# A change to a kernel

A Trainium2 kernel in Tile. Each change is traced through the code before it is run; then its result is given, and at the end why.

## The inputs

From the reference program:

~~~python
D_MODEL = 1024
BATCH = 1
SEQ = 512
DEPTH = 2
GRID_W = 64
CTX_LEN = 256
EPS = 1e-6
CONV_DIM = 512
CONV_WIDTH = 31
MLSTM_HEADS = 4
MLSTM_QK = 64
MLSTM_V = 128
MLSTM_CHUNK = 64
AB_SIZES = (CONV_DIM, CONV_DIM, MLSTM_HEADS * MLSTM_QK, MLSTM_HEADS * MLSTM_QK,
            MLSTM_HEADS * MLSTM_V, MLSTM_HEADS * MLSTM_V, 4 * MLSTM_HEADS)
AB_IN = sum(AB_SIZES)
AB_OUT = CONV_DIM + MLSTM_HEADS * MLSTM_V
MLA_HEADS = 16
MLA_Q_LORA = 512
MLA_KV_LORA = 256
MLA_NOPE = 64
MLA_ROPE = 32
MLA_V = 64
MLA_QK = MLA_NOPE + MLA_ROPE
MLA_IN = MLA_Q_LORA + MLA_KV_LORA + MLA_ROPE
ROPE_BASE = 10000.0
ATTN_BLOCK = 128
FFN_DIM = 2816
FFN_CONV_WIDTH = 3
DA_HEADS = 4
DA_HEAD_DIM = 64
DA_V_DIM = 2 * DA_HEAD_DIM
DA_QK = 2 * DA_HEADS * DA_HEAD_DIM
DA_WIDTH = DA_HEADS * DA_V_DIM
DIL_GROUPS = ((128, 1), (512, 4), (2048, 16))
DB_HEADS = 8
DB_HEAD_DIM = 64
DB_WIDTH = DB_HEADS * DB_HEAD_DIM
N_BRANCH = 2
FFN_HIDDEN = -(-8 * D_MODEL // (3 * 256)) * 256
Q_BLOCK = 128
def setup_inputs(seed=0):
    out = dict(first_inputs(seed))
    for name, value in second_inputs(seed + 1).items():
        if name != "x":
            out[name + "_2"] = value
    return out
def setup_inputs(seed=0):
    import zlib
    import numpy as np
    out = dict(_drawn_inputs(seed))
    spreads = {}
    factors = {'ab_ln_b': 4.162,
     'mla_q_norm': 8.0,
     'mla_q_gain': 8.0,
     'mla_k_gain': 8.0,
     'ffn_conv_b': 4.343}
    for name, (base, spread) in spreads.items():
        noise = np.random.default_rng([zlib.crc32(name.encode()), seed]).standard_normal(out[name].shape)
        drawn = base * np.exp(spread * noise) if base else spread * noise
        out[name] = jnp.asarray(drawn.astype(out[name].dtype))
    for name, factor in factors.items():
        out[name] = (out[name] * factor).astype(out[name].dtype)
    return out
~~~

## The kernel

This version passes the check below. Parts that the changes do not touch are left out, as marked.

~~~python
import math
from contextlib import ExitStack, contextmanager
from itertools import chain
import numpy as np
import concourse.bass as bass
import concourse.tile as tile
import concourse.bacc as bacc
from concourse import mybir
from concourse.bass_utils import run_bass_kernel_spmd
F32 = mybir.dt.float32
F32R = mybir.dt.float32r
AF = mybir.ActivationFunctionType
ALU = mybir.AluOpType
AX = mybir.AxisListType
PSUM = bass.MemoryType.PSUM
P = 128
D = 1024
KD = 8
T = 512
TC = 256
TA = T + TC
EPS = 1e-6
# ... lines 23 to 109 left out
def host(inputs):
# ... lines 111 to 161 left out
    for l in range(2):
        for n, up, dn in (("f", "ffn_w_in", "ffn_w_out"), ("s", "w_gate_up_2", "w_down_2")):
# ... lines 164 to 169 left out
            for kt in PARTS:
                out.append(_chunks(wd[k0 * P : (k0 + kt) * P], kt, 256).reshape(-1))
# ... lines 172 to 177 left out
    hp = np.concatenate([np.arange(64), 64 + rp])
    wq = g["mla_w_uq"][0].reshape(512, 16, 96)[:, :, hp].reshape(512, 4, 384)
# ... lines 180 to 183 left out
    for l in range(2):
# ... lines 185 to 188 left out
        qs = []
        for gi in range(3):
            b = 1536 * (gi + 1)
            qs.append(w[:, b : b + 512].reshape(D, 4, P))
            qs.append(w[:, b + 512 : b + 1024].reshape(D, 4, P))
            vs.append(w[:, b + 1024 : b + 1536])
        a[f"d_v{l}"] = _chunks(np.concatenate(vs, 1), 2, 512)
        a[f"l_qk{l}"] = _chunks(np.stack(qs, 2).reshape(D, 3072), 8, P)
        gt = w[:, 6144:].reshape(D, 2, 8, P).transpose(0, 2, 1, 3).reshape(D, 2048)
        a[f"d_gt{l}"] = _chunks(gt, 8, P)
        a[f"d_wab{l}"] = _chunks(np.concatenate([g["w_a_2"][l], g["w_b_2"][l]], 0), 8, P)
        a[f"d_wo{l}"] = _chunks(g["w_out_2"][l], 8, P)
    return a
class Prog:
    def __init__(self, tc, I, dbg=None):
# ... lines 204 to 210 stand in the diff
        return self.par_t[:rows, o + lo : o + (w if hi is None else hi)]
    def con(self, n):
        o, w = _CON[n]
        return self.con_t[:, o : o + w]
    def dump(self, name, aps):
        if self.dbg is None or name not in self.dbg:
            return
        for i, ap in enumerate(aps):
# ... lines 219 to 222 left out
    def small(self, shape, name, dtype=F32):
        self.cnt += 1
        return self.sm.tile(shape, dtype, name=f"{name}_{self.cnt}", tag=name)
    def ps(self, tag="mm"):
        self.cnt += 1
        return self.psp.tile([P, 512], F32, name=f"ps_{tag}_{self.cnt}", tag=tag)
    def tl(self, pool, shape, tag, dtype=F32, bufs=None):
        self.cnt += 1
        return pool.tile(shape, dtype, name=f"{tag}_{self.cnt}", tag=tag, bufs=bufs)
    def raw(self, src, n=WC, pool=None):
# ... lines 233 to 235 left out
    def weights(self, src, n=WC, lo=None):
# ... lines 237 to 239 left out
        self.nc.scalar.copy(h[:, :n], r[:, :n])
        (lo or self.nc.vector).tensor_tensor(l[:, :n], r[:, :n], h[:, :n].bitcast(F32), ALU.subtract)
        return h, l
    def split(self, *a, **k):
        self.split_g(*a, **k)()
    def split_g(self, hi, lo, src, scale=None, bias=None):
        nc = self.nc
        if bias is not None:
            nc.scalar.activation(hi, src, AF.Identity, bias=bias)
            return lambda: nc.vector.scalar_tensor_tensor(lo, src, bias, hi.bitcast(F32), ALU.add, ALU.subtract)
        if scale is not None:
            nc.scalar.activation(hi, src, AF.Copy, scale=scale)
            return lambda: nc.vector.scalar_tensor_tensor(lo, src, scale, hi.bitcast(F32), ALU.mult, ALU.subtract)
        nc.scalar.copy(hi, src)
        return lambda: nc.vector.tensor_tensor(lo, src, hi.bitcast(F32), ALU.subtract)
    def pin(self, ins):
        if self.pinned:
            self.tc.keep_in_program_order(ins)
        return ins
    def by_parts(self, parts, units, cost, make, factor, loop):
        left, each = iter(()), 0
        self.pinned = True
        for a, b in parts:
            t, at = 0, self.LOOP
            for u in units:
                t += cost(a, b) / 2400
                while at + each / 2 < t + 0.4 and next(left, 0) != 0:
                    at += each
                make(u, a, b)
                at = max(at, t + 0.4) + each / 3
            next(left, None)
            R = factor(a, b)
            for _ in left:
                pass
            left, each = loop(R, a, b), (b - a) * 1.13 / 256
        for _ in left:
            pass
        self.pinned = False
    LOOP = 4.0
    def mm3(self, out, a, b, first, last):
        mm = self.nc.tensor.matmul
        mm(out, a[0], b[0], start=first, stop=False)
# ... lines 282 to 290 stand in the diff
            self.run_t += x.shape[-1]
# ... lines 292 to 303 stand in the diff
        n = len(wts)
        for k, (wh, wl, c) in enumerate(wts):
            xh, xl = rhs[k]
            for (w, x, f, s) in (
                (wh, xh, k == 0, False), (wh, xl, False, False), (wl, xh, False, k == n - 1)
            ):
                for o, (lo, hi) in zip(outs, segs):
# ... lines 311 to 314 left out
    def fmk_g(self, src, rhs, segs, tag="mm", every=0):
        wh, wl = self.weights(src)
        return (yield from self.fm_g([(wh, wl, P * k) for k in range(KD)], rhs, segs, P, tag, every))
    @staticmethod
    def whole(g):
        while True:
            try:
                next(g)
            except StopIteration as e:
                return e.value
    def fm(self, *a, **k):
        return self.whole(self.fm_g(*a, **k))
# ... lines 327 to 333 stand in the diff
            for o, lhs in zip(outs, lhss):
                ah, al = lhs[k]
                mm(o[:, :n], ah, wh[:, ws], start=(k == 0), stop=False)
                mm(o[:, :n], ah, wl[:, ws], start=False, stop=False)
                mm(o[:, :n], al, wh[:, ws], start=False, stop=(k == len(wts) - 1))
        return outs
    def rstd(self, blocks, dim, eps, name, more=None):
        nc = self.nc
        n = len(blocks)
        st = self.ps("st")
        for i, b in enumerate(blocks):
# ... lines 345 to 353 left out
    def rstd_of(self, ss, n, dim, eps, name):
        nc = self.nc
        v = self.small([P, n], "rv_" + name)
        self.pin(nc.vector.tensor_scalar(v, ss, 1.0 / dim, eps, ALU.mult, ALU.add))
        r = self.small([P, n], "rs_" + name)
        self.pin(nc.gpsimd.tensor_tensor(r, v, self.nhalf[:, :n], ALU.pow))
        return r
    def over(self, cols, out, mat="I"):
        for i, c in enumerate(cols):
# ... lines 363 to 380 left out
    def factor(self, S, a, b):
        cols = [(i * P, i * P + P) for i in range((b - a) // P)]
        r = self.rstd([S[0][:, a + i : a + j] for i, j in cols], D, EPS, "x2", [S[1][:, i:j] for i, j in cols])
        one = self.last_mm
        R = self.ps("st")
        self.over([r[:, i : i + 1] for i in range(len(cols))], R)
        self.pins, self.run_t = [(self.PIN[0], one), (self.PIN[1], self.last_mm)], 0
# ... lines 388 to 394 left out
        nc.scalar.activation(th, cs, AF.Tanh, scale=0.5)
# ... lines 396 to 400 left out
    def ada_first(self, d, pool, mp):
        nc = self.nc
        ps = self.ps("ad")
# ... lines 404 to 411 left out
        nc.scalar.copy(row, ps[:, :256])
# ... lines 413 to 422 left out
    def ada(self, layer, ch):
        nc = self.nc
        ps = self.ps("ad")
# ... lines 426 to 437 left out
        nc.scalar.copy(row, ps)
# ... lines 439 to 445 left out
            mod[:, 4 * ch : 4 * ch + 4, :], mp[:, :8].rearrange("p (j i) -> p j i", i=2),
            self.par(f"ada_b{layer}", 4 * ch, 4 * ch + 4).unsqueeze(2).to_broadcast([P, 4, 2]), ALU.add,
        )
        if ch in (2, 3, 8, 9):
            nc.vector.tensor_scalar_add(mod[:, 4 * ch : 4 * ch + 4, :], mod[:, 4 * ch : 4 * ch + 4, :], 1.0)
# ... lines 451 to 461 stand in the diff
    def side(self, n=1):
        for _ in range(n):
            next(self.side_work, None)
    def m(self, layer, s, d, i):
        return self.mod[layer][:, 8 * s + d, i : i + 1]
    def first(self):
        nc, tc, I = self.nc, self.tc, self.I
        mm = nc.tensor.matmul
        hs = self.h_tiles(TA)
        with tc.tile_pool(name="n0", bufs=2) as tp, tc.tile_pool(name="raw0", bufs=self.RAW0) as rp:
            self.load_x()
            nc.sync.dma_start(self.con_t, I["con"])
            acc = [self.tl(tp, [P, TA], "sqacc") for _ in range(2)]
# ... lines 475 to 482 left out
            R = [self.ps("st") for _ in range(2)]
# ... lines 484 to 488 left out
            lat = [self.ps(t) for t in ("mm", "mm", "ml")]
            ctx = [self.ps("ml") for _ in range(2)]
            outs = [(lat[0], ctx[0][:, :TC]), (lat[1], ctx[1][:, :TC]), (lat[2],), (ctx[0][:, TC:],)]
            def product(k, u, segs):
                wh, wl, m = ws[min(u, 2)]
                w = slice(m * k, m * k + m)
                xh, xl = hs[k]
                for wt, x, f, e in ((wh, xh, k == 0, False), (wh, xl, False, False), (wl, xh, False, k == KD - 1)):
                    for o, (a, b) in zip(outs[u], segs):
                        mm(o[:m, : b - a], wt[:, w], x[:, a:b], start=f, stop=e)
            for k in range(KD):
# ... lines 500 to 502 left out
                for (a, b), i in zip(self.SEG, (0, 1)):
# ... lines 504 to 506 left out
                    self.split(hs[k][0][:, a:b], hs[k][1][:, a:b], t[:, a:b], bias=self.m(0, 0, k, i))
# ... lines 508 to 513 left out
    def turn(self, layer, s, hs, acc, tile):
        return layer, s, hs, [acc, None], tile, TA - acc.shape[1]
# ... lines 516 to 535 left out
    def staged(self, srcs, rhs, ctx=False):
        mm = self.mm
# ... lines 538 to 551 left out
        first = [self.ps() for _ in srcs[:2]]
# ... lines 553 to 559 left out
    def mixer0(self, hs, made):
        nc, tc, I = self.nc, self.tc, self.I
        SEG = self.SEG
        with tc.tile_pool(name="m0a", bufs=1) as mp, tc.tile_pool(name="m0t", bufs=2) as tp:
            def pair():
# ... lines 565 to 576 left out
            def work():
                for j in range(4):
                    accs.append((yield from self.conv_g(mp, j, hs, cw, None if j else made)))
                yield
                for j in range(4):
                    if j == self.NORM:
                        yield from self.conv_norm(mp, accs, mixc)
                    t = pair()
                    o = yield from self.fmk_g(I["ab_fm"][12 + j], hs, SEG, every=2)
                    for q, u in zip(o, t):
                        nc.scalar.activation(u, q[:, : u.shape[1]], AF.Tanh, scale=0.5)
                    th.append(t)
                    yield
# ... lines 590 to 615 left out
            for j in range(4):
                hl = [self.tl(self.hp, [P, TA], "h", F32R) for _ in range(2)]
# ... lines 618 to 652 left out
        for _ in range(n):
# ... lines 654 to 696 left out
    def conv_norm(self, mp, accs, mix):
# ... lines 698 to 707 left out
            l, c = self.ps("st"), self.ps("st")
# ... lines 709 to 711 left out
        st = self.ps("st")
# ... lines 713 to 716 left out
        R = both(mu)
# ... lines 718 to 731 left out
        R = both(self.rstd([q[:, o : o + P] for o in offs], 512, EPS, "c6"))
# ... lines 733 to 737 left out
        for j in range(4):
# ... lines 739 to 746 left out
            hl = [self.tl(mp, [P, TA], tag, F32R, bufs=n) for _ in range(2)]
# ... lines 748 to 750 left out
    def gates0(self, mp, tp, G16):
        nc = self.nc
        pt = self.ps("st")
        for tb in range(6):
            nc.tensor.transpose(pt[:, 16 * tb : 16 * tb + 16], G16[:, tb * P : tb * P + P], self.con("I")[:16, :16])
# ... lines 756 to 765 left out
        nc.scalar.activation(e, e, AF.Exp, scale=-1.0)
# ... lines 767 to 778 left out
        for dst, src in ((LI, lambda tb, d: gt[:, tb, d, 0, :]), (LF, lambda tb, d: f[:, tb, d, :])):
            nc.gpsimd.memset(dst, 0.0)
            for a, b, s0 in ((0, TC, 0), (TC, TA, 2)):
                o = self.ps("st")
                for i in range((b - a) // P):
                    sb = s0 + i
                    nc.tensor.matmul(o[0:4, i * P : i * P + P], src(sb, 0), self.con("I"), start=True, stop=True)
# ... lines 786 to 799 left out
        for xi, src in enumerate((LI, LF, F_)):
            o = self.ps("st")
            for sb in range(6):
                nc.tensor.transpose(o[:, 36 * sb : 36 * sb + 36], src[:, sb * P : sb * P + P], self.con("I")[:36, :36])
            nc.scalar.copy(T3[:, xi].rearrange("p t c -> p (t c)"), o[:, :216])
        o = self.ps("st")
# ... lines 806 to 821 left out
    def mlstm(self, tp, q, k_, v1, gate, th):
# ... lines 823 to 827 left out
                l, c = self.ps("st"), self.ps("st")
# ... lines 829 to 838 left out
        for h in range(4):
# ... lines 840 to 843 left out
            for ib in range(6):
                o = ib * P
                qi = qc[:, o : o + P] if ib < 2 else ql[:, o - TC : o - TC + P]
# ... lines 847 to 881 left out
                if ib == 3 and h < 3:
                    nxt = spread(h + 1)
# ... lines 884 to 901 left out
            def end(h=h, hs=hs, ss=ss):
                rs = self.rstd_of(ss, 6, 128, EPS, "l6")
# ... lines 904 to 906 left out
                for (a, b), t in zip(self.SEG, th[h]):
                    pt = self.ps("st")
                    for i in range((b - a) // P):
                        nc.tensor.transpose(pt[:, i * P : i * P + P], hs[:, a // P + i, :], self.con("I"))
                    nc.vector.scalar_tensor_tensor(t, t, 1.0, pt[:, : b - a], ALU.add, ALU.mult)
        end()
    def conv_ffn(self, layer, hs, ctx, begin, sq, loop=None):
        nc, tc, I = self.nc, self.tc, self.I
        segs = self.SEG if ctx else self.SEG[:1]
        lo = 0 if ctx else TC
        W = TA - lo
        up = I[f"fup{layer}"]
        with tc.tile_pool(name=f"f{layer}", bufs=1) as fp:
# ... lines 920 to 924 left out
            first = self.staged([up[i] for i in range(3)], hs, ctx)
# ... lines 926 to 961 left out
        src = self.I[f"fdn{layer}"][off + m2 * P * n : off + (m2 + 1) * P * n].rearrange("(p c) -> p c", p=P)
        return self.weights(src, n)
    def ffn_pair(self, fp, layer, j, og, ov, segs, lo, W):
# ... lines 965 to 975 left out
        nc.scalar.activation(t, y, AF.Square, scale=math.sqrt(0.044715))
        nc.vector.scalar_tensor_tensor(t, t, 1.0, y, ALU.add, ALU.mult)
        nc.scalar.activation(t, t, AF.Tanh, scale=GELU_C)
# ... lines 979 to 982 left out
        hl = (self.tl(fp, [P, W], "hid", F32R, bufs=16), self.tl(fp, [P, W], "hid", F32R, bufs=16))
        self.split(hl[0], hl[1], t)
        return hl
    def ffn_down(self, layer, hid, w, m2, segs, lo, after=None):
# ... lines 987 to 1001 left out
    def mixer1a(self, mp, hs):
        nc, tc, I = self.nc, self.tc, self.I
        SEG = self.SEG
        if True:
# ... lines 1006 to 1009 left out
            with tc.tile_pool(name="m1t", bufs=2) as tp, self.psums(5, 3):
# ... lines 1011 to 1020 left out
                for o, (a, b) in zip(self.fm([(wh, wl, 32 * k) for k in range(KD)], hs, SEG, m=32), SEG):
                    nc.scalar.copy(kr[:, a:b], o[:32, : b - a])
                pt = self.ps("st")
                for tb in range(6):
                    nc.tensor.transpose(pt[:, 32 * tb : 32 * tb + 32], kr[:, tb * P : tb * P + P], self.con("I")[:32, :32])
                k0 = self.tl(tp, [P, 6, 32], "k0")
                nc.scalar.copy(k0.rearrange("p t c -> p (t c)"), pt[:, :192])
                ksq = self.tl(tp, [P, 6, 32], "ksq")
                nc.vector.tensor_tensor(ksq, k0, k0, ALU.mult)
                nc.vector.tensor_reduce(krs, ksq, AX.X, ALU.add)
                tabs = {}
                for n in ("q", "k"):
                    tb_ = mp.tile([P, 4, 4, 16], F32, name=f"rt_{n}")
                    g = self.par(f"{n}_rope")
                    for i, (cs, lo) in enumerate((("mcos", 0), ("msin", 16), ("msin", 0), ("mcos", 16))):
# ... lines 1036 to 1048 left out
                for k in range(4):
                    (o,) = self.fmk(I["m_cq"][k], hs, SEG[:1])
                    self.split(cq[k][0], cq[k][1], o, scale=self.par("q_norm", k, k + 1))
# ... lines 1052 to 1056 left out
                        nc.gpsimd.tensor_tensor(acc[:, :T], acc[:, :T], s[:, :T], ALU.add)
                rq = self.rstd([acc[:, i * P : i * P + P] for i in range(4)], 512, EPS, "rq")
            self.lat = (cq, ckv, KR, krs, rc, rq, tabs)
    def mixer1b(self, m1, h2):
        nc, tc, I = self.nc, self.tc, self.I
# ... lines 1062 to 1070 stand in the diff
                        yield from q
                        yield from kv
                    else:
                        for n in (2, 1, 1, 1, 1):
                            for _ in range(n):
                                next(kv)
                            next(q, None)
# ... lines 1078 to 1110 stand in the diff
                    lambda: self.tl(tp, [P, 6, 256], "pT", bufs=3)[:, 0],
                )
                def unit(d, a, b):
                    w = ws[d // 4]
                    (o,) = self.fm([(w[0], w[1], 512 * k + P * (d % 4)) for k in range(2)], ohl, [(a - TC, b - TC)])
# ... lines 1116 to 1124 left out
    def mla_kv(self, tp, qd, ckv, rc, KR, krs, Ks, Vs):
        nc = self.nc
        w = self.weights(self.I["m_ukv"][qd])
        for tb in range(6):
            sl = slice(tb * P, tb * P + P)
            (o,) = self.tm([[(c[0][:, sl], c[1][:, sl]) for c in ckv]], [(w[0], w[1], 512 * k) for k in range(2)], 512)
            v = self.tl(tp, [P, 256], "V", bufs=12)
            nc.scalar.activation(v, o[:, 256:512], AF.Copy, scale=rc[:, tb : tb + 1])
            k = self.tl(tp, [P, 4, 96], "K", bufs=11)
# ... lines 1134 to 1138 left out
            ss = self.small([P, 4], "kss")
            nc.vector.tensor_reduce(ss, sq[:, :, 0:64], AX.X, ALU.add)
# ... lines 1141 to 1147 left out
            Ks.append(k)
            Vs.append(v)
            yield
    def mla_q(self, tp, qd, cq, rq, tab, Qs, scs):
        nc = self.nc
        ws = [self.weights(self.I["m_uq"][qd * 2 + i], 768) for i in range(2)]
        for tb in range(4):
            sl = slice(tb * P, tb * P + P)
# ... lines 1156 to 1159 left out
            q = self.tl(tp, [P, 4, 96], "Q", bufs=8)
            nc.scalar.activation(q.rearrange("p h c -> p (h c)"), o[:, :384], AF.Copy, scale=rq[:, tb : tb + 1])
            sq = self.tl(tp, [P, 4, 96], "qsq")
            nc.scalar.activation(sq, q, AF.Square)
            ss = self.small([P, 4], "kss")
            nc.vector.tensor_reduce(ss, sq, AX.X, ALU.add)
            r = self.rstd_of(ss, 4, 96, EPS, "k4")
            sc = self.tl(self.sm, [P, 2, 4], "qsc", bufs=8)
# ... lines 1168 to 1171 left out
            for i, src in enumerate((r1, r2, r1, r2)):
# ... lines 1173 to 1175 left out
            Qs.append(q)
            scs.append(sc)
            yield
    def mla_turn(self, tp, K, Q, h0, out):
        nc = self.nc
        ident = self.con("I")
        for h in (h0, h0 + 1):
            kt = self.tl(tp, [96, TA], "kT", bufs=4)
            for a, n in ((0, 4), (4, 2)):
                pt = self.ps("st")
                for i in range(n):
                    nc.tensor.transpose(pt[:96, i * P : i * P + P], K[a + i][:, h, :], ident)
                dst, src = kt[:, a * P : (a + n) * P], pt[:96, : n * P]
                if a == 0:
                    nc.scalar.activation(dst, src, AF.Copy, scale=self.par("k_gain", rows=96))
                else:
                    nc.vector.tensor_scalar_mul(dst, src, self.par("k_gain", rows=96))
            qt = self.tl(tp, [96, T], "qT", bufs=4)
            pt = self.ps("st")
            for i in range(4):
# ... lines 1196 to 1254 stand in the diff
        return g, xg, tile2, sq
    def pre_x(self, st, k, a, b):
        self.pre_part(st, k, a - TC, b - TC)
    def pre_part(self, st, k, a, b):
        low = self.pre_g(st, k, a, b)
        self.pin(low())
    def pre_g(self, st, k, a, b):
# ... lines 1262 to 1264 left out
        low = self.split_g(xg[k][0][:, a:b], xg[k][1][:, a:b], x, scale=self.par(g, k, k + 1))
# ... lines 1266 to 1287 left out
    def make_R(self, acc):
        r = self.rstd([acc[:, i * P : i * P + P] for i in range(4)], D, EPS, "x4")
        Rp = self.ps("st")
        self.over([r[:, i : i + 1] for i in range(4)], Rp)
        R = self.tl(self.xgp, [P, T], "R", bufs=1)
        self.nc.scalar.copy(R, Rp)
        return R
    def rope(self, ap, ps):
        nc = self.nc
        out = self.tl(ap, [P, T], "qk", bufs=self.QK)
        nc.scalar.copy(out, ps)
# ... lines 1299 to 1307 left out
    def mixer2(self, l, xg, acc, after):
        nc, tc, I = self.nc, self.tc, self.I
        av = acc.rearrange("p (i b) -> p i b", b=4)
        R = self.make_R(acc)
# ... lines 1312 to 1318 left out
        with tc.tile_pool(name=f"ma{l}", bufs=2) as ap:
# ... lines 1320 to 1348 left out
            def gates(d):
                for i in range(2):
                    yield from project(I[f"d_gt{l}"][2 * d + i], gts[d], gate)
            def stack(h):
                self.until(lambda: len(dq[h]) == 2)
# ... lines 1354 to 1356 left out
            for i, (o,) in enumerate(self.staged(srcs[:3], xg)):
                dq[i // 2].append(rope(o))
            def work():
                yield from project(srcs[3], dq[1], rope)
                yield from self.values(ap, l, 0, xg, nat, r, 0, va)
                for i in range(4, 8):
                    yield from project(srcs[i], dq[i // 2], rope)
                yield from self.values(ap, l, 1, xg, win, r, 8, vw)
                yield from self.values(ap, l, 2, xg, cls, r, 4, v1)
                for i in range(24):
                    if i == 8:
                        yield from self.values(ap, l, 3, xg, cls, r, 4, v2)
                    yield from project(I[f"l_qk{l}"][i], lq[i // 6], rope)
                for d in range(3):
                    yield from gates(d)
            def units():
                for h in range(4):
                    for qb in range(4):
                        if (h, qb) == (3, 3):
                            self.until(lambda: len(lq[0]) == 6)
                        yield 1, self.FILL[0], self.diff_unit(ap, h, qb, qk[h], va, lam, of[h], sub)
                        if (h, qb) == (0, 1):
                            qk[1] = stack(1)
                        if qb == 3 and h < 2:
                            qk[h + 2] = stack(h + 2)
                        elif qb == 3:
                            t = four(h % 2)
                            if h == 2:
                                nc.sync.dma_start(t, I["dmask"])
                                qk["dm"] = t
                            else:
                                of.extend(t[:, i] for i in range(4))
                for hp in range(4):
                    pT = []
                    for u in range(8):
                        if u == self.READY:
                            self.until(lambda: hp == 3 or len(lq[hp + 1]) == 6)
                        yield 2, self.FILL[1 + (hp > 0)], self.dil_unit(
                            ap, hp, u // 4, u % 4, lq[hp], (vw, v1, v2), qk["dm"], of[4 + hp], pT
# ... lines 1396 to 1407 stand in the diff
            S = [self.tl(ap, [P, T], "rsw", bufs=3), None]
            def made(o, d, a, b):
                self.add_sq(S, d, o, a, lambda: self.tl(ap, [P, T], "p", bufs=4))
                nc.scalar.copy(ys[d][:, a:b], o)
            for d in range(5):
# ... lines 1413 to 1418 left out
            def unit(d, a, b):
                w = ws[d - 5]
                (o,) = self.fm([(w[0], w[1], P * k) for k in range(KD)], mg, [(a, b)])
# ... lines 1422 to 1427 left out
    def until(self, cond):
        while not cond():
            self.step()
    def merge(self, ap, l, gates, gts, of):
        nc, I = self.nc, self.I
        o2 = []
        for k in range(8):
            tags = ("v", 12) if k < 6 else ("qk", self.QK)
            hl = [self.tl(ap, [P, T], tags[0], F32R, bufs=tags[1]) for _ in range(2)]
            self.split(hl[0], hl[1], of[k])
            o2.append(hl)
        lows = [self.tl(ap, [P, 4, T], "pT", F32R) for _ in range(2)]
        rest = self.tl(ap, [P, 4, T], "of", F32R, bufs=1)
        mg = []
        for d in range(KD):
            wh, wl = self.weights(I[f"d_wab{l}"][d])
            g = gts[d]
            for i in range(2):
                (q,) = self.fm([(wh, wl, P * k) for k in range(4 * i, 4 * i + 4)], o2[4 * i : 4 * i + 4], [(0, T)])
                nc.vector.scalar_tensor_tensor(g[i], g[i], 1.0, q, ALU.add, ALU.mult)
            nc.gpsimd.tensor_tensor(g[0], g[0], g[1], ALU.add)
            hl = [self.tl(ap, [P, T], "od", F32R, bufs=4) if d < 4 else rest[:, d - 4], lows[d // 4][:, d % 4]]
            self.split(hl[0], hl[1], g[0], scale=0.5)
            mg.append(hl)
# ... lines 1452 to 1468 left out
    def values(self, ap, l, vi, xg, blocks, r, r0, out):
        nc = self.nc
        mm = self.mm
        outs = [self.ps() for _ in blocks]
        for c in range(4):
            wh, wl = self.weights(self.I[f"d_v{l}"][4 * vi + c])
            for kk in range(2):
                k = 2 * c + kk
                ws = slice(512 * kk, 512 * kk + 512)
                for o, block in zip(outs, blocks):
# ... lines 1479 to 1484 left out
        for i, o in enumerate(outs):
            v = self.tl(ap, [P, T], "v", bufs=12)
            if i % 2:
                nc.scalar.activation(v, o, AF.Copy, scale=r[:, r0 + i : r0 + i + 1])
            else:
                nc.vector.tensor_scalar_mul(v, o, r[:, r0 + i : r0 + i + 1])
            out.append(v)
        yield
    def stack(self, ap, t, q, k):
        nc = self.nc
        halves = (slice(0, 64), slice(64, 128))
        def swapped(src):
            sw = self.tl(ap, [P, T], "rsw", bufs=3)
            for c, r in enumerate(halves):
# ... lines 1499 to 1502 left out
        for src, to in ((k, kt), (q, qt)):
            sw = swapped(src)
            for c, r in enumerate(halves):
                nc.scalar.copy(to[r, c], src[r])
                o = halves[1 - c]
                if src is k:
                    nc.gpsimd.tensor_copy(to[o, c], sw[o])
                    nc.vector.tensor_tensor(kl[r], k[r], to[r, c].bitcast(F32), ALU.subtract)
                else:
# ... lines 1512 to 1536 stand in the diff
                retire(fill)
# ... lines 1538 to 1543 stand in the diff
        q, k, kl = qk
        sl = slice(qb * P, qb * P + P)
        sm = self.small([P, 2], "dsm")
        ps_, s_ = [], []
        for c in range(2):
            s = self.ps("st")
            s_.append(s)
            r = slice(64 * c, 64 * c + 64)
            pe(mm(s, q[:, c, sl], k[:, c], start=True, stop=False))
            pe(mm(s, q[r, c, sl], kl[r], start=False, stop=True))
            mx = self.small([P, 1], "mx")
            nc.vector.tensor_reduce(mx, s, AX.X, ALU.max)
            nc.vector.tensor_scalar_mul(mx, mx, -0.125)
            p = self.tl(ap, [P, T], "p", bufs=4)
            nc.scalar.activation(p, s, AF.Exp, bias=mx, scale=0.125, accum_out=sm[:, c : c + 1])
            ps_.append(p)
            if c == 0:
                yield
        rs = self.small([P, 2], "drs")
        nc.vector.reciprocal(rs, sm)
        nc.vector.tensor_tensor(rs[:, 1:2], rs[:, 1:2], lam, ALU.mult)
        nc.vector.tensor_scalar_mul(ps_[1], ps_[1], rs[:, 1:2])
        nc.vector.scalar_tensor_tensor(ps_[0], ps_[0], rs[:, 0:1], ps_[1], ALU.mult, ALU.add)
        yield
        if qb == 0:
            self.aT = self.tl(ap, [P, 4, 4, P], "pT")
            self.ss = self.small([P, 4], "dss")
        aT, ss = self.aT, self.ss
        for kb in range(4):
            pe(nc.tensor.transpose(s_[0][:, kb * P : kb * P + P], ps_[0][:, kb * P : kb * P + P], ident))
        nc.scalar.copy(aT[:, qb].rearrange("p k q -> p (k q)"), s_[0])
        yield
        self.until(lambda: len(va) == 4)
        o = s_[1][:, :P]
        for kb in range(4):
            pe(mm(o, aT[:, qb, kb], va[kb][:, h * P : h * P + P], start=(kb == 0), stop=(kb == 3)))
        nc.scalar.copy(of[:, sl], o)
        nc.scalar.activation(ps_[0][:, :P], o, AF.Square, accum_out=ss[:, qb : qb + 1])
        self.spare = s_[0]
        if qb < 3:
# ... lines 1584 to 1588 left out
        pt = self.spare if h < 3 else self.ps("st")
        for i in range(4):
            pe(nc.tensor.transpose(pt[:, i * P : i * P + P], ov[:, i], ident))
        nc.scalar.activation(of, pt, AF.Copy, scale=sub)
    def dil_unit(self, ap, hp, c, b, t, vs, dm, of, pTs):
        nc, pe = self.nc, self.pe
        mm, ident = nc.tensor.matmul, self.con("I")
        r0 = 64 * c
        cv = [a[r0 : r0 + 64].rearrange("p (i b) -> p i b", b=4) for a in t]
        s = self.ps("st")
# ... lines 1599 to 1609 left out
        mx = self.small([P, 1], "mx")
        nc.vector.tensor_tensor_reduce(p, s, dm[:, b], 1.0, -3e38, ALU.add, ALU.max, mx)
        nc.vector.tensor_scalar_mul(mx, mx, -0.125)
        sm = self.small([P, 1], "sm")
        nc.scalar.activation(p, p, AF.Exp, bias=mx, scale=0.125, accum_out=sm)
        rs = self.small([P, 1], "rsm")
# ... lines 1616 to 1626 left out
        o = self.ps("st")
# ... lines 1628 to 1646 left out
    def ffn2(self, l, xg, acc, nxt, after):
        nc, tc, I = self.nc, self.tc, self.I
        R = self.make_R(acc)
        with tc.tile_pool(name=f"sf{l}", bufs=1) as fp, tc.tile_pool(name=f"st{l}", bufs=2) as tp:
# ... lines 1651 to 1653 left out
            def hidden(g, u):
# ... lines 1655 to 1661 left out
                hl = [self.tl(tp, [P, T], "hid", F32R, bufs=16) for _ in range(2)]
# ... lines 1663 to 1684 left out
            first = [o for (o,) in self.staged([I[f"sup{l}"][i] for i in range(3)], xg)]
# ... lines 1686 to 1706 left out
    def psums(self, mm, st, two=0, **more):
        return Psums(self, dict(mm=mm, st=st, two=two, **more))
    def run(self, out, stop=None):
        nc, tc, I = self.nc, self.tc, self.I
        self.NPOOL = 10
        self.stop = stop
        with (
            tc.tile_pool(name="cons", bufs=1) as cp,
            tc.tile_pool(name="small", bufs=4) as self.sm,
            tc.tile_pool(name="w", bufs=3) as self.wp,
        ):
# ... lines 1718 to 1729 left out
            with tc.tile_pool(name="xl", bufs=8) as self.xlp, ExitStack() as late:
# ... lines 1731 to 1752 left out
        src = self.I["xT"]
# ... lines 1754 to 1758 left out
    def block1(self):
        nc, tc, I = self.nc, self.tc, self.I
        def both():
            return [[c, t] for c, t in zip(self.xc, self.xl)]
        with (
            tc.tile_pool(name="xc", bufs=8) as self.xcp, tc.tile_pool(name="ad", bufs=1) as self.adp,
            tc.tile_pool(name="h1", bufs=16) as self.hp,
        ):
# ... lines 1767 to 1778 left out
            m1 = ExitStack()
            self.mixer1a(m1.enter_context(tc.tile_pool(name="m1", bufs=1, side="right")), st[2])
        self.h2 = ExitStack()
# ... lines 1782 to 1784 left out
class Psums:
# ... lines 1786 to 1797 left out
        self.before = getattr(self.prog, "psp", None)
        self.prog.psp = self
# ... lines 1800 to 1803 left out
        self.prog.psp = self.before
    def tile(self, shape, dt, name, tag):
        return self.pools[tag].tile(shape, dt, name=name, tag=tag)
    def two(self):
        self.prog.cnt += 1
        return self.pools["two"].tile([P, 2, 512], F32, name=f"two_{self.prog.cnt}", tag="two")
def kernel(**inputs):
    arrays = host(inputs)
    nc = bacc.Bacc("TRN2", target_bir_lowering=False, num_devices=1)
    ins = {k: nc.dram_tensor("in_" + k, list(v.shape), F32, kind="ExternalInput").ap() for k, v in arrays.items()}
# ... lines 1814 to 1819 left out
~~~

## The check

Each version is built for the chip and then run in the instruction-level simulator with its race detector on. The run must end, and the outputs must be finite and agree with the reference within bounds. A version can fail by a data race, a semaphore race, a deadlock, NaN or inf, wrong values, a read of memory that it has not written, or a refusal by the build. The simulator fills memory that was never written with NaN and refuses most reads of bytes that still belong to an earlier tile. Tile gives a tile its slot at its first write; tiles of one tag take their slots in the order in which the code first writes them, while other ready work may be reordered; a deadlock over slots is found when the kernel is built.

## Change 1, to the kernel above

~~~diff
--- before.py
+++ after.py
@@ -204,7 +204,8 @@
         self.tc, self.nc, self.I = tc, tc.nc, I
         self.dbg = dbg
         self.pins = []
-        self.pinned = self.strict = False
+        self.pinned = False
+        self.marks = []
         self.cnt = self.cols = self.owed = 0
     def par(self, n, lo=0, hi=None, rows=P):
         o, w = _PAR[n]
@@ -282,9 +283,13 @@
         mm(out, a[0], b[1], start=False, stop=False)
         mm(out, a[1], b[0], start=False, stop=last)
     def pe(self, ins):
-        if self.strict:
-            self.tc.keep_in_program_order(ins)
+        self.last_pe = ins
         return ins
+    def mark(self):
+        self.marks.append(self.last_pe)
+        self.pins = [(0, self.marks[-self.LAG])] if len(self.marks) >= self.LAG else []
+        self.run_t = 0
+    LAG = 6
     def mm(self, out, w, x, **k):
         self.cols += x.shape[-1]
         if self.pins:
@@ -292,12 +297,12 @@
             if len(self.pins) > 1 and self.run_t >= self.pins[1][0]:
                 self.pins.pop(0)
             t, ins = self.pins[0]
-            if t + 12000 < self.run_t:
+            if t + 12000 < self.run_t and not self.marks:
                 self.pins = []
             elif t <= self.run_t:
                 with self.tc.issue_after(ins.ins):
                     return self.nc.tensor.matmul(out, w, x, **k)
-        return self.pe(self.nc.tensor.matmul(out, w, x, **k))
+        return self.nc.tensor.matmul(out, w, x, **k)
     def fm_g(self, wts, rhs, segs, m=P, tag="mm", every=0):
         mm = self.mm
         outs = [self.ps(tag) for _ in segs]
@@ -327,7 +332,7 @@
     def fmk(self, *a, **k):
         return self.whole(self.fmk_g(*a, **k))
     def tm(self, lhss, wts, n, tags=("mm",) * 2 + ("ml",) * 3 + ("st",)):
-        mm = self.nc.tensor.matmul
+        mm = self.mm
         outs = [self.ps(t) for _, t in zip(lhss, tags)]
         for k, (wh, wl, c) in enumerate(wts):
             ws = slice(c, c + n)
@@ -451,11 +456,13 @@
         yield
     def fill(self, us):
         self.owed += 2400 * us
-        while self.owed > 0 and self.step():
-            pass
+        while self.owed > 0:
+            if not self.step():
+                self.owed = 0
+    WAIT = 1
     def step(self):
         c = self.cols
-        if next(self.side_work, 0) == 0:
+        if next(self.side_work, 0) in (0, self.WAIT):
             return False
         self.owed -= self.cols - c
         return True
@@ -1062,9 +1069,11 @@
         cq, ckv, KR, krs, rc, rq, tabs = self.lat
         if True:
             with tc.tile_pool(name="m1b", bufs=2) as tp, self.psums(2, 2, 2):
-                new, first, nxt = {}, [], []
+                new = [([], [], [], []) for _ in range(4)]
+                turned = [([], []) for _ in range(4)]
+                heads = [[] for _ in range(4)]
+                nxt = []
                 def make(qd):
-                    new[qd] = ([], [], [], [])
                     q = self.mla_q(tp, qd, cq, rq, tabs["q"], *new[qd][2:])
                     kv = self.mla_kv(tp, qd, ckv, rc, KR, krs, *new[qd][:2])
                     if qd:
@@ -1078,33 +1087,49 @@
                         nxt.append(make(1))
                         for _ in range(self.EARLY):
                             next(nxt[0])
-                    yield from self.mla_turn(tp, new[qd][0], new[qd][2], 0, first)
-                def out(qd, ohl):
+                    yield from turn(qd, 0)
+                def turn(qd, i):
+                    return self.mla_turn(tp, new[qd][0], new[qd][2], 2 * i, turned[qd][i])
+                def out(qd):
                     for mg in range(2):
                         w = self.weights(I["m_o"][mg * 4 + qd])
                         for di in range(4):
                             d = 4 * mg + di
-                            (o,) = self.fm([(w[0], w[1], 512 * k + P * di) for k in range(2)], ohl, [(0, T)])
+                            (o,) = self.fm([(w[0], w[1], 512 * k + P * di) for k in range(2)], heads[qd], [(0, T)])
                             xs = self.xs(d, TC, TA)
                             nc.vector.scalar_tensor_tensor(xs, o, self.m(1, 2, d, 0), xs, ALU.mult, ALU.add)
                             yield
+                def work():
+                    for qd in range(4):
+                        while self.at < qd:
+                            yield self.WAIT
+                        yield from turn(qd, 1)
+                        if qd < 3:
+                            yield from make(qd + 1) if qd else nxt[0]
+                        if qd:
+                            yield from out(qd - 1)
+                def units():
+                    for qd in range(4):
+                        self.at = qd
+                        for i in range(2):
+                            self.until(lambda: len(turned[qd][i]) == 2)
+                            if (qd, i) == (3, 0):
+                                m1.close()
+                                self.hp = h2.enter_context(tc.tile_pool(name="h2", bufs=16, side="right"))
+                            for g in range(2):
+                                for h in range(2):
+                                    for qi in range(2):
+                                        yield 1, self.FILLM[qd], self.mla_unit(
+                                            tp, new[qd][1], new[qd][3], i, g, h, qi, turned[qd][i][h], heads[qd]
+                                        )
                 for _ in make(0):
                     pass
-                left = iter(())
-                for qd in range(4):
-                    if qd == 3:
-                        m1.close()
-                        self.hp = h2.enter_context(tc.tile_pool(name="h2", bufs=16, side="right"))
-                    K, V, Q, qs = new.pop(qd)
-                    turned, first, second = first, [], []
-                    self.side_work = chain(
-                        self.mla_turn(tp, K, Q, 2, second),
-                        nxt[0] if qd == 0 else make(qd + 1) if qd < 3 else (), left,
-                    )
-                    ohl = [self.mla_pair(tp, V, qs, 2 * i, kq) for i, kq in enumerate((turned, second))]
-                    self.side(99)
-                    if qd < 3:
-                        left = out(qd, ohl)
+                self.side_work = work()
+                self.owed = 0
+                self.attend(units())
+                while self.step():
+                    pass
+                ohl = heads[3]
                 ws = [self.weights(I["m_o"][mg * 4 + 3]) for mg in range(2)]
                 st = self.turn(
                     1, 3, self.h_tiles(T), self.tl(tp, [P, TA], "p", bufs=4)[:, :T],
@@ -1196,59 +1221,63 @@
                 nc.tensor.transpose(pt[:96, i * P : i * P + P], Q[i][:, h, :], ident)
             nc.scalar.activation(qt, pt[:96], AF.Copy, scale=self.par("q_gain", rows=96))
             out.append((kt, qt))
+            self.cols += 20 * P
             yield
-    def mla_pair(self, tp, V, qs, h0, turned):
-        nc = self.nc
+    FILLM = ((0.8, 0.7, 0.5),) * 4
+    def mla_unit(self, tp, V, qs, pair, g, i, qi, turned, out):
+        nc, pe = self.nc, self.pe
         ident = self.con("I")
-        kT, qT = zip(*turned)
-        hl = [self.tl(tp, [P, T], "mo", F32R, bufs=8) for _ in range(2)]
-        for g in range(2):
-            pTs = []
-            for i, h in enumerate((h0, h0 + 1)):
-                pT = self.tl(tp, [P, 6, 256], "pT", bufs=3)
-                pTs.append(pT)
-                for qi in range(2):
-                    qb = 2 * g + qi
-                    s = self.psp.two()
-                    self.side(1 + (not i and not qi))
-                    for c in range(2):
-                        nc.tensor.matmul(
-                            s[:, c, :384], qT[i][:, qb * P : qb * P + P], kT[i][:, c * 384 : c * 384 + 384],
-                            start=True, stop=True,
-                        )
-                    mx = self.small([P, 1], "mx")
-                    nc.vector.tensor_reduce(mx, s[:, :, :384], AX.XY, ALU.max)
-                    nb = self.small([P, 1], "nb")
-                    nc.vector.tensor_tensor(nb, mx, qs[qb][:, 1, h : h + 1], ALU.mult)
-                    p = self.tl(tp, [P, TA], "p", bufs=4)
-                    sm = self.small([P, 1], "sm")
-                    nc.scalar.activation(
-                        p.rearrange("p (c n) -> p c n", c=2), s[:, :, :384], AF.Exp, bias=nb,
-                        scale=qs[qb][:, 0, h : h + 1], accum_out=sm,
-                    )
-                    rs = self.small([P, 1], "rsm")
-                    nc.vector.reciprocal(rs, sm)
-                    nc.vector.tensor_scalar_mul(p, p, rs)
-                    for a, n in ((0, 4), (4, 2)):
-                        pt = self.ps("st")
-                        for j in range(n):
-                            nc.tensor.transpose(pt[:, j * P : j * P + P], p[:, (a + j) * P : (a + j + 1) * P], ident)
-                        dst = pT[:, a : a + n, qi * P : qi * P + P]
-                        src = pt[:, : n * P].rearrange("p (k q) -> p k q", k=n)
-                        if (a == 0) == (qi == 0):
-                            nc.vector.tensor_copy(dst, src)
-                        else:
-                            nc.scalar.copy(dst, src)
-            o = self.ps()[:, :256]
-            for kb in range(6):
-                for i, h in enumerate((h0, h0 + 1)):
-                    nc.tensor.matmul(
-                        o[64 * i : 64 * i + 64], V[kb][:, 64 * h : 64 * h + 64],
-                        pTs[i][:, kb, :], start=(kb == 0), stop=(kb == 5),
-                    )
-            qs_ = slice(g * 256, g * 256 + 256)
-            self.split(hl[0][:, qs_], hl[1][:, qs_], o)
-        return hl
+        kT, qT = turned
+        h = 2 * pair + i
+        qb = 2 * g + qi
+        s = self.psp.two()
+        for c in range(2):
+            pe(nc.tensor.matmul(
+                s[:, c, :384], qT[:, qb * P : qb * P + P], kT[:, c * 384 : c * 384 + 384], start=True, stop=True
+            ))
+        mx = self.small([P, 1], "mx")
+        nc.vector.tensor_reduce(mx, s[:, :, :384], AX.XY, ALU.max)
+        nb = self.small([P, 1], "nb")
+        nc.vector.tensor_tensor(nb, mx, qs[qb][:, 1, h : h + 1], ALU.mult)
+        p = self.tl(tp, [P, TA], "p", bufs=4)
+        sm = self.small([P, 1], "sm")
+        nc.scalar.activation(
+            p.rearrange("p (c n) -> p c n", c=2), s[:, :, :384], AF.Exp, bias=nb, scale=qs[qb][:, 0, h : h + 1],
+            accum_out=sm,
+        )
+        rs = self.small([P, 1], "rsm")
+        nc.vector.reciprocal(rs, sm)
+        nc.vector.tensor_scalar_mul(p, p, rs)
+        yield
+        if qi == 0:
+            if i == 0:
+                self.pTs = []
+            self.pTs.append(self.tl(tp, [P, 6, 256], "pT", bufs=3))
+        pTs = self.pTs
+        for b, (a, n) in enumerate(((0, 4), (4, 2))):
+            pt = s[:, b]
+            for j in range(n):
+                pe(nc.tensor.transpose(pt[:, j * P : j * P + P], p[:, (a + j) * P : (a + j + 1) * P], ident))
+            dst = pTs[i][:, a : a + n, qi * P : qi * P + P]
+            src = pt[:, : n * P].rearrange("p (k q) -> p k q", k=n)
+            if (a == 0) == (qi == 0):
+                nc.vector.tensor_copy(dst, src)
+            else:
+                nc.scalar.copy(dst, src)
+        yield
+        if (i, qi) != (1, 1):
+            return
+        if g == 0:
+            out.append([self.tl(tp, [P, T], "mo", F32R, bufs=8) for _ in range(2)])
+        o = self.ps()[:, :256]
+        for kb in range(6):
+            for c in range(2):
+                pe(nc.tensor.matmul(
+                    o[64 * c : 64 * c + 64], V[kb][:, 128 * pair + 64 * c : 128 * pair + 64 * c + 64],
+                    pTs[c][:, kb, :], start=(kb == 0), stop=(kb == 5),
+                ))
+        qs_ = slice(g * 256, g * 256 + 256)
+        self.split(out[pair][0][:, qs_], out[pair][1][:, qs_], o)
     HALF = ((0, 256), (256, 512))
     def pre(self, g, tile2, sq):
         xg = [[self.tl(self.xgp, [P, TX], "xg", F32R) for _ in range(2)] for _ in range(KD)]
@@ -1396,12 +1425,10 @@
                         )
             self.side_work = work()
             self.owed = 0
-            self.strict = True
             self.fill(self.FILL[3][0])
             qk[0] = stack(0)
             self.fill(self.FILL[3][1])
             self.attend(units())
-            self.strict = False
             self.side(999)
             mg = self.merge(ap, l, gates, gts, of)
             ys = [self.tl(ap, [P, T], "v", bufs=12) for _ in range(KD)]
@@ -1512,25 +1539,28 @@
                     nc.scalar.copy(to[o, c], sw[o])
                     nc.vector.tensor_tensor(to[o, c], sw[o], to[o, c].bitcast(F32), ALU.subtract)
         return qt, kt, kl
-    FILL = ((1.2, 3.7, 1.2, 1.2), (3, 2, 1), (2, 1.2, 0.7), (4, 12))
+    FILL = ((1.2, 3.7, 1.2, 1.2), (3.5, 2.2, 1.2), (2, 1.2, 0.7), (4, 12))
     READY = 5
     def attend(self, units):
         now, late = [], None
+        def stage(u):
+            next(u, 0)
+            self.mark()
         def retire(fill):
             nonlocal late
             u = now.pop(0)
-            next(u, 0)
+            stage(u)
             self.fill(fill[1])
-            next(u, 0)
+            stage(u)
             if late:
-                next(late, 0)
+                stage(late)
             late = u
             self.fill(fill[2])
         for ahead, fill, u in units:
-            next(u)
-            if ahead == 1:
+            stage(u)
+            if len(fill) > 3:
                 self.fill(fill[3])
-                next(u)
+                stage(u)
             now.append(u)
             self.fill(fill[0])
             if len(now) > ahead:
@@ -1538,6 +1568,7 @@
         while now:
             retire(fill)
         next(late, 0)
+        self.marks, self.pins = [], []
     def diff_unit(self, ap, h, qb, qk, va, lam, of, sub):
         nc, pe = self.nc, self.pe
         mm, ident = nc.tensor.matmul, self.con("I")
~~~

### Trace

1. The diff in order.
 - Init drops `strict` and adds `marks`.
 - `pe` now records `last_pe`. `mark` keeps one PE instruction per stage and sets `pins` to the sixth from the end.
 - `mm` keeps pins while marks exist and no longer calls `pe`.
 - `tm` goes through `self.mm`, so its columns count and it takes pins.
 - `fill` zeroes `owed` on a failed step; `step` treats the value 1 as "wait".
 - `mixer1b` gets `new`, `turned`, `heads`, a side generator `work` and a stream `units`. Tags touched: K 11, V 12, Q 8, qsc 8, kT/qT 4, mo 8, pT 3, p 4.
 - `mla_turn` adds 2560 columns per head.
 - `mla_pair` becomes `mla_unit`; the transposes move from `st` banks into the two banks of `s`.
 - `mixer2` drops `strict`, the dilated FILL grows, and `attend` marks each stage, with its extra stage chosen by `len(fill) > 3`.

2. Can `mark` read `last_pe` before it exists, or index badly? `stage` runs `next(u, 0)` first, and the first stage of `mla_unit` and of `diff_unit` issues through `pe`. `marks[-self.LAG]` is read only under `len(self.marks) >= self.LAG`. With five marks, pins is empty; with six, it names the first. A finished `late` generator only repeats the last mark. `attend` ends with `self.marks, self.pins = [], []`, so no edge outlives it.

3. Which stage count does each unit get? `diff_unit` uses `FILL[0]`, four entries, so it keeps its extra `stage(u)`. Dilated units have three entries, as does `FILLM`. For mla: stage 1 (scores, softmax) at entry, stage 2 (transposes) and stage 3 (PV) both inside `retire`. Stage 3 ends in `return` or falls off the end; `next(u, 0)` absorbs that.

4. Order of names, quad 0. `make(0)` is drained, filling `new[0]` and `turned[0][0]`. `units` sets `self.at = 0` before its first unit, and `work` is first stepped only after that, so `self.at` exists. `until(len(turned[0][0]) == 2)` passes immediately. At (0,1) it steps `work`, whose first act is `turn(0, 1)`. `yield from make(qd + 1) if qd else nxt[0]` selects the already-started `make(1)` for quad 0. No `until` can spin on WAIT, because `self.at = qd` precedes it.

5. Does `step` mistake ordinary yields? The printed generators yield None, and None is not in `(0, 1)`. The yield inside `fm_g` lies in left-out lines, but `out` uses `fm`, which drains it. On WAIT, `fill` sets `owed = 0` and its loop ends.

6. Budget per quad. Each unit fills 0.8+0.7+0.5 = 2.0 µs, 4800 columns; 16 units give 76800. Side work in a middle quad:
 - two turns, 2 × 5120;
 - q, 4×12×384 = 18432;
 - kv, 6×6×512 = 18432;
 - `out`, 8×6×512 = 24576.

 The sum is 71680, so it ends near unit 15 and then waits.

7. Could `out(2)` read `heads[2]` before its last PV is traced? At quad 3 there is no make, so `out(2)` follows `turn(3, 1)` directly, while u15 of quad 2 is still in `now`. After u16's stage 1, `fill(0.8)` owes 1920 at most: one head of the turn (2560) leaves -640. `retire(u15)` traces transposes, then `fill(0.7)` raises owed to 1040: the second head leaves -1520. Next is `stage(u)`, the PV of u15 writing `heads[2][1]`. `out(2)` comes after it. `fill` never leaves `owed` positive, so no surplus can break this. If `until` steps `make(3)` at entry, owed only becomes more negative.

8. Slots of kT. `turn(qd, 0)` takes two, `turn(qd, 1)` two more, and `turn(qd+1, 0)` reuses the first pair. In a middle quad that turn begins after 5120+36864 = 41984 columns, about 8.7 units in; pair 0's eight stage 1s are already traced. In quad 0, EARLY (value not shown) shortens `make(1)`, so the fifth kT may be traced before units 6 and 7. The sixth kT's copy waits for those score matmuls. They need only a `two` slot, freed by older units' copies; neither uses `st`, so the blocked turn holds nothing they need. No cycle.

9. Other slots. The 12th K needs K(0)[0], released by `turn(0, 1)`, traced independently of it. Q and qsc hold two quads; qsc of quad 2 starts only with at ≥ 1, when every quad-0 stage 1 is traced. V(2)[0] needs quad 0's PVs: it follows all of q (18432 columns, almost four units into quad 1), whereas u15 retires beside u16.

10. mo and the two `mm` banks are the dangerous pairing. If quad 2's PVs waited on mo slots with both `mm` banks held while `out(0)` still needed one, it would lock. `out(0)` finishes near unit 15 of quad 1; quad 2's first mo write is in unit 3's retire, roughly 19 units in. The same spacing holds for `out(1)` and quad 3.

11. `s[:, b]` reuse. Transposes write banks that the reduce and the Exp read. The `p` they transpose comes from that Exp, then the scaling, so data dependence orders them, and Tile adds the WAR edge. Each unit's copies read `s` before unit n+2 gets the slot; two units are live, two slots exist. The Trainium skill's PSUM page says any two engines in one bank and quadrant collide; this is one tracked tile with the copies in separate banks, so Tile's same-bank serialisation covers it. Psums is 2+2+2×2 = 8 banks.

12. pT. `self.pTs` is renewed at i = 0, qi = 0, and captured as `pTs` before the yield; stages 2 and 3 of one unit are consecutive in `retire`. The PV at (1,1) sees both heads with both query halves. Three slots hold a group plus the next group's first. V columns `128 * pair + 64 * c` equal the old 64*h. The accumulations for c = 0 and 1 start in partitions 0–63 and 64–127, different quadrants, so neither first matmul clears the other's bits.

13. `m1.close()` after `turned[3][0]` has two entries: `make(3)` is then at or past its last yield, and cq, ckv, KR and tabs have no later reader. `turn(3, 1)` reads K and Q from `tp`, and qsc lies in `sm`.

14. Dropped `strict`. Data dependences and slot waits remain tracked; the new pins only point from later matmuls to earlier PE work, so they add no backward edge. In `mixer2` they are weaker than the former order. The larger dilated FILL traces gates earlier; the `gts` allocation is left out, so its slots cannot be checked here.

15. Weighing: no unwritten read, lost wait or certain slot cycle appears. The riskiest access is `out(2)` reading `heads[2]`, closed by the owed count in step 7 and the `stage(u)` PV ahead of it. The remaining doubt is a slot deadlock in left-out lines, or the builder's treatment of the pins. The forecast is a pass.

Verdict before the run: it passes the check (chance of passing: 80 in 100).

### Result

The version passed the check.

## Why change 1 passed

A near version deadlocked:

~~~text
DeadlockException: Deadlock detected!
Tile V_1768_10482 (needed by I-10483, InstActivation from kernel.py::1156) is waiting for a slot of tag 'V' of pool 'm1b' (bufs=12); all of that tag's slots are held by V_1407_9232, V_1414_9254, V_1435_9321, V_1450_9376, V_1465_9431, V_1480_9486, V_1567_9786, V_1580_9821, V_1588_9852, V_1601_9895, V_1617_9947, V_1625_9978.
Tile whi_1956_11165 (needed by I-11167, InstTensorCopy from kernel.py::241) is waiting for a slot of tag 'whi' of pool 'w' (bufs=3); all of that tag's slots are held by whi_1765_10471, whi_1827_10681, whi_1848_10771.
[cut]
~~~

From that version to this one:

~~~diff
--- before.py
+++ after.py
@@ -457,6 +457,7 @@
     def fill(self, us):
         self.owed += 2400 * us
-        while self.owed > 0 and self.step():
-            pass
+        while self.owed > 0:
+            if not self.step():
+                self.owed = 0
     WAIT = 1
     def step(self):
~~~

The riskiest place is quad 2's first V tile. V has 12 slots and a quad takes six, so that tile needs one of quad 0's slots, freed only by quad 0's last PV matmuls. Those are traced in `retire` beside quad 1's first unit.

What keeps the order is `self.owed = 0` after a failed step. Quad 0's side work is at most 47104 columns (two turns 10240, q 18432, kv 18432, no `out`). Its fills before `self.at = 1` come to 30.8 µs, 73920 columns. `work` therefore reaches `yield self.WAIT` early, and the unused budget is thrown away.

The near version kept it: at least 26816, plus 1920 at quad 1's first fill. That burst traces `turn(1, 1)`, all of q and at least two kv tiles before the last unit of quad 0 has its PV.

The message fits: V_1768 waits while twelve older V tiles, likely quads 0 and 1, hold the tag. The later PV likely cannot get an `mm` bank behind kv's products. The whi wait is likely downstream.

The deciding rule, that tiles of one tag are first written in code order, comes from the check's text; the slot shortage is in the message.

On a chip. No chip run of this version is shown, and a pass in the simulator leaves that open.

The trace in hindsight. Steps 7 and 9 decided it: step 7 names the property (`fill` never leaves `owed` positive), and step 9 names the V slots, without joining the two.

Step 9: "almost four units into quad 1" is short. `turn(1, 1)` comes before q, so 5120 + 18432 = 23552 columns, about 4.9 units at 4800.

Step 4: "At (0,1) it steps `work`" is false. `fill` first steps `work` in unit 0, eight units earlier.

Step 6 budgets only a middle quad; the large surplus arises in quad 0, which has no `out`.

Step 8's quad 0 case rested on the unseen EARLY, and step 14 on the left-out `gts` allocation. The pass settles both for the build and simulator.

To carry over. Where a generator traces side work on a column budget and can report "wait", check whether unused budget carries over: a later burst can trace a tile before the last reader of the slot it needs. Do the sum for the phase with the least side work among those that end in a wait.
